# A change to a kernel

A Trainium2 kernel in raw Bass. Each change is traced through the code before it is run; then its result is given, and at the end why.

## The inputs

From the reference program:

~~~python
D_MODEL = 1024
BATCH = 1
SEQ = 1024
DEPTH = 1
MIX_WIDTH = D_MODEL
C_CONV = MIX_WIDTH // 2
CONV_HEADS = 8
C_POOL = MIX_WIDTH - C_CONV
POOL_WINDOWS = (2, 4, 8, 16)
N_POOL_GROUPS = len(POOL_WINDOWS)
POOL_GROUP = C_POOL // N_POOL_GROUPS
CONV_K = 31
D_FF = ((8 * D_MODEL // 3 + 255) // 256) * 256
D_PLE = 256
EPS = 1e-6
kernel_name = "hybrid_conformer_conv_multiscale_pool_block"
_drawn_inputs = setup_inputs
def setup_inputs(seed: int = 0) -> dict:
    key = jax.random.key(seed)
    ks = jax.random.split(key, 20)
    L, D = DEPTH, D_MODEL
    n = lambda k, shape, fan: jax.random.normal(k, shape, jnp.float32) * (fan ** -0.5)
    gain = lambda k, shape: 1.0 + 0.05 * jax.random.normal(k, shape, jnp.float32)
    return {
        "x": jax.random.normal(ks[0], (BATCH, SEQ, D), jnp.float32),
        "p": jax.random.normal(ks[1], (DEPTH, BATCH, SEQ, D_PLE), jnp.float32),
        "g_mix": gain(ks[2], (L, D)),
        "w_in": n(ks[3], (L, D, 2 * C_CONV + C_POOL), D),
        "conv_w": n(ks[4], (L, CONV_K, C_CONV), CONV_K),
        "conv_b": 0.02 * jax.random.normal(ks[5], (L, C_CONV), jnp.float32),
        "ln_g": gain(ks[6], (L, C_CONV)),
        "ln_b": 0.02 * jax.random.normal(ks[7], (L, C_CONV), jnp.float32),
        "pool_w": n(ks[8], (L, N_POOL_GROUPS, POOL_GROUP, POOL_GROUP), POOL_GROUP),
        "pool_scale": gain(ks[9], (L, C_POOL)),
        "w_out": n(ks[10], (L, MIX_WIDTH, D), MIX_WIDTH),
        "g_ffn": gain(ks[11], (L, D)),
        "w_gate_up": n(ks[12], (L, D, 2 * D_FF), D),
        "w_down": n(ks[13], (L, D_FF, D), D_FF),
        "g_ple_gate": gain(ks[14], (L, D)),
        "w_ple_gate": n(ks[15], (L, D, D), D),
        "w_ple_up": n(ks[16], (L, D_PLE, D), D_PLE),
        "g_ple_post": gain(ks[17], (L, D)),
        "g_final": gain(ks[18], (D,)),
    }
def setup_inputs(seed=0):
    import zlib
    import numpy as np
    out = dict(_drawn_inputs(seed))
    spreads = {}
    factors = {'conv_b': 3.937, 'ln_b': 8.0, 'g_ple_gate': 8.0, 'g_ple_post': 3.139}
    for name, (base, spread) in spreads.items():
        noise = np.random.default_rng([zlib.crc32(name.encode()), seed]).standard_normal(out[name].shape)
        drawn = base * np.exp(spread * noise) if base else spread * noise
        out[name] = __import__('jax').numpy.asarray(drawn.astype(out[name].dtype))
    for name, factor in factors.items():
        out[name] = (out[name] * factor).astype(out[name].dtype)
    return out
~~~

## The kernel

This version passes the check below. Parts that the changes do not touch are left out, as marked.

~~~python
import math
from contextlib import ExitStack
import numpy as np
import concourse.bass as bass
from concourse import mybir
F32, F32R, BF16 = mybir.dt.float32, mybir.dt.float32r, mybir.dt.bfloat16
ALU, ACT = mybir.AluOpType, mybir.ActivationFunctionType
P = 128
EPS = 1e-6
BANK = 512
HEADPAD = 16
DMA = 16
def hybrid_block(nc, x, p, g_mix, w_in, conv_w, conv_b, ln_g, ln_b, pool_w, pool_scale, w_out,
                 g_ffn, w_gate_up, w_down, g_ple_gate, w_ple_gate, w_ple_up, g_ple_post,
                 g_final, out):
    SEQ, D = x.shape[1], x.shape[2]
    C = conv_w.shape[2]
    TAPS = conv_w.shape[1]
    GROUPS = pool_w.shape[1]
    F = w_down.shape[1]
    DP = p.shape[3]
    TT = SEQ // P
# ... lines 23 to 26 left out
    HT = TT // HALVES
    NCH = F // (2 * P)
    QUADS = F // P
    PAIRS = QUADS // 2
# ... lines 31 to 41 left out
    w_pg_v = w_ple_gate[0].rearrange("(k p) n -> p k n", p=P)
# ... lines 43 to 46 left out
    with ExitStack() as ctx:
# ... lines 48 to 53 left out
        def over(name, shape, of, skip=0, dt=F32):
            return nc.alloc_sbuf_tensor_at(name, shape, dt, offset=place[of] + skip)
        def sem(name):
            return ctx.enter_context(nc.semaphore(name))
# ... lines 58 to 67 left out
        raw = sb("raw", [P, 4, 1024])
        raw_b = sb("raw_b", [P, 2, 1024])
        wide = sb("wide", [P, 4, SEQ + HEADPAD])
        scr = sb("scr", [P, 3, 1024])
        gain = sb("gain", [P, D])
        junk = sb("junk", [P, 1024], BF16)
# ... lines 74 to 79 left out
        pw_raw = sb("pw_raw", [P, GROUPS * P])
        neg_half = sb("neg_half", [P, 1])
        ss = sb("ss", [P, 5 * TT + 3])
# ... lines 83 to 88 left out
        gtmp = over("gtmp", [P, 8, BANK], "resid")
        s4 = over("s4", [P, 4, BANK], "resid", u_bytes)
        in_s = over("in_s", [P, 4, BANK], "resid", u_bytes)
        wa_hi = over("wa_hi", [P, 2, BANK], "resid", u_bytes + 8192, F32R)
        wa_lo = over("wa_lo", [P, 2, BANK], "resid", u_bytes + 12288, F32R)
        wc_hi = over("wc_hi", [P, 3, BANK], "scr", 0, F32R)
        wc_lo = over("wc_lo", [P, 3, BANK], "scr", 6144, F32R)
        keep = over("keep", [P, 32, BANK], "act_hi")
        ring_hi = [over(f"ring_hi{e}", [P, 2, BANK], "raw_b" if e == 2 else "wide", 8192 * (e % 2), F32R)
                   for e in range(3)]
        ring_lo = [over(f"ring_lo{e}", [P, 2, BANK], "raw_b" if e == 2 else "wide", 8192 * (e % 2) + 4096, F32R)
                   for e in range(3)]
# ... lines 101 to 110 stand in the diff
        def s1(m):
            return (gain[:, 0:BANK] if m == 3 else scr[:, 2, 0:BANK]).rearrange("p (k s) -> p k s", k=4)
        def a21(m):
            return (gain[:, BANK:2 * BANK] if m == 3 else scr[:, 2, BANK:2 * BANK]).rearrange("p (k s) -> p k s", k=4)
# ... lines 115 to 120 left out
        def pair(b):
            return ps[:, b:b + 2, :].rearrange("p a b -> p (a b)")
# ... lines 123 to 125 left out
        gain_ok = sem("gain_ok")
# ... lines 127 to 132 left out
        gfin_in = sem("gfin_in")
# ... lines 134 to 137 left out
        ss_ok = sem("ss_ok")
        ms_ok = sem("ms_ok")
# ... lines 140 to 155 left out
        e_sq = sem("e_sq")
# ... lines 157 to 188 left out
        fa_lo = sem("fa_lo")
# ... lines 190 to 192 left out
        fs4_ok = sem("fs4_ok")
# ... lines 194 to 210 left out
        d_mm = sem("d_mm")
# ... lines 212 to 225 left out
        ab_in = [sem(f"ab_in{j}") for j in range(6)]
        et_ok = sem("et_ok")
        e_hi = sem("e_hi")
        e_lo = sem("e_lo")
# ... lines 230 to 237 stand in the diff
        rows_done = sem("rows_done")
        rows_added = sem("rows_added")
        pg_hi = sem("pg_hi")
        pg_lo = sem("pg_lo")
# ... lines 242 to 246 left out
        fin_ok = sem("fin_ok")
        fin_act_ok = sem("fin_act_ok")
        xg_ok = sem("xg_ok")
# ... lines 250 to 276 left out
        def x_tile(t, norm):
            return xres[:, (t, t % 4, EVEN_ODD[t])[min(norm, 2)], :]
        HEAD = ((0, 1), (0, 2), (1, 1), (1, 2), (0, 6), (0, 5), (0, 7), (0, 3), (0, 4),
                (1, 6), (1, 5), (1, 7), (1, 3), (1, 4))
        ORDER = HEAD + tuple((q, i) for q in range(2, QUADS) for i in (1, 2, 6, 5, 7, 3, 4))
# ... lines 282 to 307 left out
        STEPS = 7 * PAIRS
        def e_step(n):
            return n // PAIRS, E_ORDER[n // PAIRS], n % PAIRS
        def t_count(n):
            pi, i, j = e_step(n)
            return sum(PAIRS for k in E_ORDER[:pi] if k in (5, 6, 7, 4)) + j
        def a_slot(n):
            s = n % 6
            return raw[:, s, 0:BANK] if s < 4 else keep[:, 23 + 4 * (s - 4), :]
        def b_slot(n):
            s = n % 6
            return raw[:, s, BANK:2 * BANK] if s < 4 else keep[:, 25 + 4 * (s - 4), :]
        def b2_slot(n):
            pi, i, j = e_step(n)
            c = (j if i == 5 else PAIRS + j) % 3
            return keep[:, 31, :] if c == 2 else gain[:, c * BANK:(c + 1) * BANK]
        def loads_of(n):
            return sum(3 if e_step(k)[1] in E_B2 else 2 for k in range(n % 6, n + 1, 6))
# ... lines 326 to 337 stand in the diff
        def xg_place(t):
            first = 1 + 4 * (t % 2)
            return keep[:, first:first + 3:2, :]
# ... lines 341 to 346 left out
        FA, FS = 3 * HT, HT
# ... lines 348 to 356 left out
            return w[:, first + k // 2, (k % 2) * BANK:(k % 2 + 1) * BANK]
        def pg_hi_form(i, k):
            if i in (1, 2):
# ... lines 360 to 382 stand in the diff
            return at.rearrange("p (k s) -> p k s", k=4)
# ... lines 384 to 390 stand in the diff
        def cols_stripe(w, m):
            return w[:, m, :].rearrange("p (k n) -> p k n", k=KD)
        block = ctx.enter_context(nc.Block())
        @block.sync
        def _(sp):
            def load_gain(g):
                sp.dma_start(gain[:, :], g.partition_broadcast(P)).then_inc(gain_in, DMA)
            def load_cols(view, lo, hi):
                for j, first in enumerate((lo, hi)):
                    sp.dma_start(raw[:, 2 * j:2 * j + 2, :].rearrange("p a (b n) -> p (a b) n", n=256),
                                 view[:, :, bass.ds(first, 256)]).then_inc(raw_in[j], DMA)
            def load_stripe(j, half, signal):
                first = j * C + half * P
                piece = raw[:, 2 * j:2 * j + 2, :].rearrange("p a (b n) -> p (a b) n", n=256)
                sp.dma_start(piece[:, :, half * P:(half + 1) * P], w_in_v[:, :, first:first + P]).then_inc(signal[j], DMA)
            def load_rows(j, rows):
                sp.dma_start(raw[:, 2 * j:2 * j + 2, :], rows).then_inc(raw_in[j], DMA)
# ... lines 408 to 410 left out
            sp.dma_start(raw_b[0:1, 0, :], g_mix).then_inc(gain_in, DMA)
# ... lines 412 to 418 left out
            sp.dma_start(scr[0:TAPS, 2, 0:C], conv_w[0]).then_inc(const_in, DMA)
# ... lines 420 to 430 left out
            sp.dma_start(raw_b[:, :, :].rearrange("p a (t d) -> p (a t) d", d=DP), p_v).then_inc(rawb_in, DMA)
# ... lines 432 to 436 left out
            sp.dma_start(raw_b[:, :, :], w_pu_v).then_inc(rawb_in, DMA)
# ... lines 438 to 440 left out
            for t in range(TT):
# ... lines 442 to 445 left out
                sp.dma_start(e_dram[t], raw_b[:, t % 2, :]).then_inc(e_stored[t % 2], DMA)
# ... lines 447 to 473 left out
            def load_step(n):
# ... lines 475 to 477 left out
                elif n >= 4:
                    sp.wait_ge(d_mm, len(ORDER))
                if j == 0:
                    sp.wait_ge(in_stored[E_FORM[i]], DMA * PAIRS)
# ... lines 482 to 484 left out
                if i in E_B2:
                    f, d = E_B2[i]
                    if i == 7 or j >= 3:
                        sp.wait_ge(et_ok, t_count(n) - 2 if j >= 3 else PAIRS - 2 + j)
# ... lines 489 to 508 left out
            store_pair(PAIRS - 1)
            for n in range(6, STEPS):
                load_step(n)
                if n in X_LOAD:
                    t = X_LOAD[n]
                    if t == 0:
                        for form in range(7):
                            sp.wait_ge(in_stored[form], DMA * PAIRS)
# ... lines 517 to 526 stand in the diff
                sp.wait_ge(fin_ok, t + 1)
                sp.dma_start(out_v[EVEN_ODD[t]], x_tile(t, 3)).then_inc(out_stored[t % 2], DMA)
            def next_e(t):
# ... lines 530 to 533 left out
            sp.dma_start(raw_b[:, 0, :], g_ple_post[0].partition_broadcast(P)).then_inc(gfin_in, DMA)
            load_e(1)
            sp.dma_start(raw_b[:, 1, :], g_final.partition_broadcast(P)).then_inc(gfin_in, DMA)
# ... lines 537 to 549 left out
            sp.wait_ge(fin_ok, TT)
            sp.dma_start(out_v[EVEN_ODD[t]][:, C0], x_tile(t, 3)[:, C0]).then_inc(out_stored[1], DMA)
# ... lines 552 to 554 left out
        def _(pool):
            def rms(n, ready, ms_done, done, k_ready, k=None):
# ... lines 557 to 561 left out
                pool.tensor_tensor(rs[:, n:n + 1], ss[:, n:n + 1], neg_half[:, :], ALU.pow).then_inc(done, 1)
            def lo(dst, src, hi, done):
                pool.tensor_tensor(dst, src, hi.bitcast(F32), ALU.subtract).then_inc(done, 1)
# ... lines 565 to 572 left out
            pool.memset(raw_b[0:1, 1, 0:P], 1.0).then_inc(ident_ok, 1)
# ... lines 574 to 592 left out
            def gate_u(n):
# ... lines 594 to 596 left out
                pool.tensor_tensor(u, u, sigmoid_b(n), ALU.mult).then_inc(u_ok, 1)
            def sum_taps(j):
                pool.wait_ge(taps_in, j + 1)
                if j < KC:
                    pool.tensor_tensor(scr[:, 2, :], scr[:, 2, :], wide[:, 0, HEADPAD:], ALU.add).then_inc(taps_more, 1)
                    pool.wait_ge(taps_more, j)
                pool.tensor_tensor(gain[:, :], gain[:, :], scr[:, 2, :], ALU.add).then_inc(taps_sum, 1)
# ... lines 604 to 637 left out
            def window(s):
# ... lines 639 to 641 left out
                for j in range(g + 1):
# ... lines 643 to 646 left out
                    pool.tensor_tensor(dst[:, HEADPAD:], src[:, HEADPAD:],
                                       src[:, HEADPAD - sh:HEADPAD + SEQ - sh], ALU.add).then_inc(win_step, 1)
# ... lines 649 to 653 left out
                pool.tensor_tensor(first, first, head[:, g, 0:2 << g], ALU.mult).then_inc(head_ok, 1)
# ... lines 655 to 729 left out
            def e_rms(t):
                rms(4 * TT + t, e_sq, e_ms, e_rs, t + 1)
            def times_post(t):
                pool.wait_ge(e_sq, t + 1)
                if t == 0:
# ... lines 735 to 752 stand in the diff
                rms(3 * TT + t, ss_ok, ms_ok, rs_ok, 3 * TT + t + 1)
# ... lines 754 to 768 stand in the diff
                norm_4(2 * m + 1)
                e_post(2 * m + 3)
# ... lines 771 to 787 stand in the diff
        def _(act):
            def copy(dst, src, done, scale=1.0):
                act.activation(dst, src, ACT.Copy, scale=scale).then_inc(done, 1)
            def split_cols(m, raw_count, dst=ws_hi, at=None, signal=None):
                act.wait_ge((signal or raw_in)[m % 2], raw_count)
                copy(cols_stripe(dst, m if at is None else at), cols_of(raw, m), w_hi)
            def split_row(r, dst, raw_count):
                act.wait_ge(raw_in[r // 2], raw_count)
                copy(dst, raw[:, r, :], w_hi)
            def square(t, norm):
                n = norm * TT + t
                if n:
                    act.wait_ge(ss_ok, n)
                act.activation(junk[:, :], x_tile(t, norm), ACT.Square, accum_out=ss[:, n:n + 1]).then_inc(ss_ok, 1)
            def turned_hi(t, norm):
                n = norm * TT + t
                for j in range(2):
                    act.wait_ge(turned, 2 * n + j + 1)
                    copy(act_hi[:, 4 * j:4 * j + 4, t * P:(t + 1) * P],
# ... lines 807 to 837 left out
            def copy_p(k):
# ... lines 839 to 841 left out
                act.activation(wide[:, 1, HEADPAD:], pair(6), ACT.Copy).then_inc(p_copied, 1)
# ... lines 843 to 908 left out
            def scale_shift(n):
# ... lines 910 to 914 left out
                act.activation(ps[:, b, :], ps[:, b, :], ACT.Identity, bias=lnb[:, c:c + 1],
                               scale=lng[:, c:c + 1]).then_inc(y_ok, 1)
# ... lines 917 to 996 left out
            def hi_b(q):
                act.wait_ge(gu_in[q % 2], 2 * DMA * (q // 2 + 1))
                if q >= 2:
                    act.wait_ge(d_mm, d_done(q - 2, 2))
# ... lines 1001 to 1006 left out
            def hi_t12(q):
                act.wait_ge(t12_ok, 2 * q + 2)
                if q:
                    act.wait_ge(d_mm, d_done(q - 1, 5))
# ... lines 1011 to 1013 left out
            def hi_t34(q):
                act.wait_ge(t34_ok, 2 * q + 2)
                if q:
                    act.wait_ge(d_mm, d_done(q - 1, 4))
# ... lines 1018 to 1020 left out
            def hi_b22(q):
                if q:
                    act.wait_ge(d_mm, d_done(q - 1, 3))
# ... lines 1024 to 1031 left out
            def copy_p1(q):
                act.wait_ge(d_mm, d_done(q, 1))
# ... lines 1034 to 1038 left out
            def copy_u2(q):
                act.wait_ge(d_mm, d_done(q, 6))
# ... lines 1041 to 1045 left out
            def copy_p5(q):
                act.wait_ge(d_mm, d_done(q, 5))
# ... lines 1048 to 1058 left out
            def sigmoid_1(q):
                act.wait_ge(d_mm, d_done(q, 4))
# ... lines 1061 to 1065 left out
            def step_hi(n):
# ... lines 1067 to 1070 left out
                elif n == 2:
                    act.wait_ge(t12_lo, QUADS)
                    act.wait_ge(t34_lo, QUADS)
                else:
                    act.wait_ge(fs34_lo, 2)
                copy(ring_hi[n % 3][:, 0, :], a_slot(n), e_hi)
# ... lines 1077 to 1099 stand in the diff
                act.wait_ge(rs_ok, n + 1)
                if t >= 2:
                    act.wait_ge(turned, 2 * n - 2)
                else:
                    act.wait_ge(et_ok, 3 * PAIRS + 2 * (t + 1))
                copy(xg_place(t), x_tile(t, 2).rearrange("p (a n) -> p a n", a=2), xn_ok, scale=rs[:, n:n + 1])
            def even_high(m):
                n = 2 * TT + 2 * m
                for j in range(2):
# ... lines 1109 to 1111 left out
                    else:
                        act.wait_ge(et_ok, 3 * PAIRS + 6 + 2 * j)
                    copy(x_form(1 + j, 0), quarter(2 + j), fa_hi)
            def a21_copy(m):
                act.wait_ge(turned, 2 * (2 * TT + 2 * m + 1) + 1)
                act.wait_ge(fs1_ok, FS + m)
                act.wait_ge(fs3_ok, FS + m)
                copy(g_a21, quarter(odd_bank(m)), a21_ok)
            def odd_high(m):
                act.wait_ge(turned, 2 * (2 * TT + 2 * m + 1) + 2)
                if m:
                    act.wait_ge(pg_mm, 7 * m)
                    act.wait_ge(fs1_ok, FS + m + 1)
# ... lines 1125 to 1127 left out
            def sum_high(m, i):
                ready, done = {6: (fs2_ok, fs2_hi), 5: (fs1_ok, fs1_hi), 7: (fs3_ok, fs34_hi), 3: (fs4_ok, fs34_hi)}[i]
                act.wait_ge(ready, FS + m + 1)
# ... lines 1131 to 1156 left out
            def square_e(t, squares):
                act.wait_ge(e_in[t % 3], DMA * (t // 3 + 1))
                if t:
                    act.wait_ge(e_sq, t)
                act.wait_ge(ss_ok, squares)
                act.activation(junk[:, :], e_place(t), ACT.Square,
                               accum_out=ss[:, 4 * TT + t:4 * TT + t + 1]).then_inc(e_sq, 1)
# ... lines 1164 to 1166 left out
            def square_half(t, c, at, count):
                act.wait_ge(ss_ok, count - 1)
                act.activation(junk[:, c], x_tile(t, 3)[:, c], ACT.Square, accum_out=ss[:, at:at + 1],
                               scale=D ** -0.5).then_inc(ss_ok, 1)
# ... lines 1171 to 1194 left out
            for i in (7, 3):
                act.wait_ge(fs4_ok, 4)
# ... lines 1197 to 1213 left out
                    hi_b22(q + 1)
            for n in range(3):
                step_hi(n)
# ... lines 1217 to 1224 stand in the diff
                    t = n - 6 * PAIRS - 3
                    act.wait_ge(ed_ok, 21 + t)
                    square(t, 2)
                if n in (6 * PAIRS + 5, 6 * PAIRS + 6):
                    gate_norm(n - 6 * PAIRS - 5)
                if n == 6 * PAIRS + 8:
                    even_high(0)
            def square_odd(t):
                act.wait_ge(ed_ok, 25 + t - 4)
                square(t, 2)
# ... lines 1235 to 1241 left out
            square_odd(4)
# ... lines 1243 to 1245 left out
            sigmoid(0, c11_ok, QUADS + 1)
            even_high(1)
            gate_p5(0)
# ... lines 1249 to 1267 stand in the diff
                square_out(2 * m - 2)
                gate_norm(2 * m + 2)
                square_out(2 * m - 1)
# ... lines 1271 to 1276 left out
                square_e(2 * m + 1, 3 * TT + 2 * m)
# ... lines 1278 to 1281 left out
                square_e(2 * m + 2, 3 * TT + 2 * m)
            m, t = PAIRS_G - 1, TT - 1
            sigmoid_21(m - 1, C0)
            odd_high(m)
            act.wait_ge(e_sq, 2 * m + 1)
            gate_p1(m)
            square_out(t - 3)
# ... lines 1289 to 1294 stand in the diff
            act.wait_ge(e_sq, TT)
            act.wait_ge(res_ok, t)
            square_half(t - 1, C0, 4 * TT - 2, 3 * TT + 7)
            sigmoid(1, c12_ok, QUADS + m + 1)
            act.wait_ge(res_ok, t + 1)
            square_half(t, C1, 4 * TT - 1, 3 * TT + 8)
# ... lines 1301 to 1303 left out
            square_half(t - 1, C1, 5 * TT, 3 * TT + 9)
# ... lines 1305 to 1309 left out
            act.wait_ge(xg_ok, 1)
            last = raw[:, 2, C0]
            act.activation(last, last, ACT.Copy, scale=rs[:, 4 * TT - 1:4 * TT]).then_inc(fin_act_ok, 1)
            act.wait_ge(fin_act_ok, 1)
            act.dma_start(out_v[EVEN_ODD[t]][:, C1], last).then_inc(out_stored[1], DMA)
        @block.tensor
        def _(pe):
# ... lines 1317 to 1340 left out
            def turn(t, norm):
                n = norm * TT + t
                pe.wait_ge(xn_ok, n + 1)
                for j in range(2):
                    if norm == 0 and t >= 2:
                        pe.wait_ge(act_lo_ok, 2 * n + j - 3)
                    if norm == 1 and t >= 2:
                        if t % 2:
                            pe.wait_ge(fa_lo, 3 * (t // 2))
                        else:
                            pe.wait_ge(fs4_ok, t // 2)
                    if norm == 2 and j == 0:
                        if t < 2:
                            pe.wait_ge(ed_ok, 24 + 2 * t)
                        elif t % 2 == 0:
                            pe.wait_ge(fs4_ok, FS + t // 2)
                            pe.wait_ge(fa_lo, FA + 3 * (t // 2) - 1)
                        elif t == 3:
                            pe.wait_ge(ed_ok, 28)
                        else:
                            pe.wait_ge(fa_lo, FA + 3 * (t // 2))
# ... lines 1362 to 1372 left out
            for d in range(2):
                last = pe.matmul(ps[:, 2 + d, :], raw_b[0:1, 1, 0:P], raw_b[0:1, 0, d * BANK:(d + 1) * BANK],
                                 start=True, stop=True)
                last.then_inc(gain_ok, 1)
# ... lines 1377 to 1404 left out
            pe.wait_ge(gain_ok, 3)
# ... lines 1406 to 1563 left out
            def quad_part(q, i):
# ... lines 1565 to 1567 left out
                if i == 1:
                    pe.wait_ge(fa_lo, 11)
# ... lines 1570 to 1591 left out
                if i == 4:
                    pe.wait_ge(fa_lo, 12)
# ... lines 1594 to 1604 left out
                last.then_inc(d_mm, 1)
# ... lines 1606 to 1630 left out
            def gate_part(m, i):
# ... lines 1632 to 1652 left out
                if i == 4:
                    pe.wait_ge(fa_lo, FA + 3 * m + 3)
# ... lines 1655 to 1660 left out
            pe.wait_ge(pg_lo, len(PG_ORDER))
# ... lines 1662 to 1674 left out
        def _(dve):
            def lo(dst, src, hi, done):
                dve.tensor_tensor(dst, src, hi.bitcast(F32), ALU.subtract).then_inc(done, 1)
# ... lines 1678 to 1684 left out
            def normed(t, norm, gains):
                n = norm * TT + t
                if n == 0:
                    dve.wait_ge(gain_ok, 1)
                elif n == 5:
                    dve.wait_ge(gain_ok, 3)
# ... lines 1691 to 1695 left out
                for c in (slice(0, BANK), slice(BANK, D)) if n == 0 else (slice(0, D),):
                    if n == 0 and c.start:
                        dve.wait_ge(gain_ok, 2)
# ... lines 1699 to 1740 left out
            def convolve(j, between):
# ... lines 1742 to 1749 left out
                for n, k in enumerate(range(OWN[j], TAPS)):
# ... lines 1751 to 1753 left out
                    dve.scalar_tensor_tensor(out=conv_c if k == last_odd else acc,
# ... lines 1755 to 1757 left out
                                             op0=ALU.mult, op1=ALU.add).then_inc(taps_done, 1)
# ... lines 1759 to 1761 left out
                dve.tensor_tensor(conv_c, even, conv_c, ALU.add).then_inc(taps_done, 1)
            def ln_stats(tiles):
# ... lines 1764 to 1769 left out
                for t in tiles:
                    dve.wait_ge(mv_ok, t + 1)
                    dve.tensor_scalar(mv[:, t, 1:2], mv[:, t, 1:2], EPS, None, ALU.add).then_inc(var_ok, 1)
            def ln_scale(tiles):
                for t in tiles:
                    dve.wait_ge(lrs_ok, t + 1)
                    dve.tensor_scalar(conv_o[:, :, t * P:(t + 1) * P],
                                      ps[:, LN_BANK[t // HT][t % HT], :].rearrange("p (c s) -> p c s", c=KC),
                                      mv[:, t, 0:1], lrs[:, t:t + 1], ALU.subtract, ALU.mult).then_inc(n_ok, 1)
            def silu(n):
                y = ps[:, SILU_BANK[n], :]
                dve.wait_ge(y_ok, n + 1)
                dve.tensor_tensor(y, y, sig_place(n), ALU.mult).then_inc(silu_ok, 1)
# ... lines 1783 to 1794 left out
            def add_x(t):
                dve.wait_ge(x_in[t], 2 * DMA)
                if t >= 4:
                    dve.wait_ge(x1_stored[t % 4], DMA)
                    dve.wait_ge(ss_ok, TT + t - 3)
# ... lines 1800 to 1842 left out
            def pair_forms(m):
# ... lines 1844 to 1847 left out
                dve.tensor_tensor(s3[:, :, cols], quarter(0), a21(m), ALU.subtract).then_inc(fs3_ok, 1)
# ... lines 1849 to 1851 left out
                dve.tensor_tensor(s1(m), quarter(5), a21(m), ALU.add).then_inc(fs1_ok, 1)
                dve.wait_ge(fs1_ok, m + 1)
                dve.tensor_tensor(s2[:, :, cols], s1(m), quarter(0), ALU.subtract).then_inc(fs2_ok, 1)
                dve.wait_ge(fs2_ok, m + 1)
                dve.tensor_tensor(s4[:, :, cols], quarter(1), s2[:, :, cols], ALU.subtract).then_inc(fs4_ok, 1)
# ... lines 1857 to 1882 left out
            def c11(q):
                dve.wait_ge(p1_ok, q + 1)
                dve.wait_ge(d_mm, d_done(q, 2))
                dve.tensor_tensor(gtmp[:, q % 2, :], ps[:, Z_BANK[q % 2], :], gtmp[:, q % 2, :], ALU.add)\
                   .then_inc(c11_ok, 1)
            def gs_0(q):
                dve.wait_ge(sig0_ok, q + 1)
                dve.tensor_tensor(gate_place(q, 0), gtmp[:, q % 2, :], gate_place(q, 0), ALU.mult).then_inc(gs0_ok, 1)
            def c22(q):
                dve.wait_ge(p5_ok, q + 1)
                dve.wait_ge(d_mm, d_done(q, 7))
                dve.tensor_tensor(gtmp[:, 3, :], ps[:, X_BANK[q % 2], :], gtmp[:, 3, :], ALU.add).then_inc(c22_ok, 1)
            def in_0(q):
                dve.wait_ge(u2_ok, q + 1)
                dve.wait_ge(d_mm, d_done(q, 3))
                dve.tensor_tensor(gtmp[:, 2, :], ps[:, Z_BANK[q % 2], :], gtmp[:, 2, :], ALU.add).then_inc(c12_ok, 1)
                dve.wait_ge(c12_ok, q + 1)
                dve.wait_ge(gs0_ok, q + 1)
                dve.tensor_tensor(gate_place(q, 0), gate_place(q, 0), gtmp[:, 2, :], ALU.mult).then_inc(in0_ok, 1)
            def in_1(q):
# ... lines 1903 to 1907 left out
                dve.tensor_tensor(gate_place(q, 1), gate_place(q, 1), gtmp[:, 3, :], ALU.mult).then_inc(in1_ok, 1)
            def in_forms(j):
# ... lines 1910 to 1917 left out
                dve.tensor_tensor(in_s[:, 0, :], a21_, a22, ALU.add).then_inc(in_s_ok, 1)
                dve.tensor_tensor(in_s[:, 2, :], a11, a21_, ALU.subtract).then_inc(in_s_ok, 1)
                dve.wait_ge(in_s_ok, 4 * j + 1)
                dve.tensor_tensor(in_s[:, 1, :], in_s[:, 0, :], a11, ALU.subtract).then_inc(in_s_ok, 1)
                dve.wait_ge(in_s_ok, 4 * j + 3)
                dve.tensor_tensor(in_s[:, 3, :], a12, in_s[:, 1, :], ALU.subtract).then_inc(in_s_ok, 1)
# ... lines 1924 to 1968 left out
            def step_t(n):
                pi, i, j = e_step(n)
                dve.wait_ge(ab_in[n % 6], DMA * loads_of(n))
                if n == PAIRS:
# ... lines 1973 to 1985 stand in the diff
                dve.wait_ge(e_hi, 2 * n + 1)
                lo(ring_lo[n % 3][:, 0, :], a_slot(n), ring_hi[n % 3][:, 0, :], e_lo)
                dve.wait_ge(e_hi, 2 * n + 2)
                lo(ring_lo[n % 3][:, 1, :], b_source(n), ring_hi[n % 3][:, 1, :], e_lo)
            def step_sum(pi, m):
# ... lines 1991 to 1993 left out
                dve.wait_ge(ed_mm, 4 * (PAIRS * (pi + 1) - 1) + m + 1)
# ... lines 1995 to 1997 left out
                dve.tensor_tensor(x_, x_, ps[:, E_BANKS[E_SET[pi]][m], :], ALU.add).then_inc(ed_ok, 1)
            def even_low(m):
                for j in range(2):
                    dve.wait_ge(fa_hi, FA + 3 * m + j + 1)
                    lo(x_form(1 + j, 1), quarter(2 + j), x_form(1 + j, 0), fa_lo)
# ... lines 2003 to 2005 left out
            in_forms(PAIRS - 1)
            for n in range(3, STEPS):
                pi, i, j = e_step(n)
# ... lines 2009 to 2014 stand in the diff
                if pi and first_sum <= j < first_sum + 4:
                    step_sum(pi - 1, j - first_sum)
                if n == 6 * PAIRS + 9:
# ... lines 2018 to 2020 left out
            def sums(m):
                b = odd_bank(m)
                dve.wait_ge(a21_ok, FS + m + 1)
# ... lines 2024 to 2027 left out
                dve.tensor_tensor(x_sum(7), quarter(2), g_a21, ALU.subtract).then_inc(fs3_ok, 1)
                dve.wait_ge(turned, 2 * (2 * TT + 2 * m + 1) + 2)
                if m == 0:
                    dve.wait_ge(fa_hi, FA + 3)
                dve.wait_ge(fs1_lo, FS + m)
                dve.tensor_tensor(x_sum(5), quarter(b + 1), g_a21, ALU.add).then_inc(fs1_ok, 1)
                dve.wait_ge(fs1_ok, FS + m + 1)
                dve.wait_ge(fs2_lo, 2 + m)
                dve.tensor_tensor(x_sum(6), x_sum(5), quarter(2), ALU.subtract).then_inc(fs2_ok, 1)
            def last_sum(m):
                dve.wait_ge(fs2_ok, FS + m + 1)
                dve.tensor_tensor(x_sum(3), quarter(3), x_sum(6), ALU.subtract).then_inc(fs4_ok, 1)
# ... lines 2040 to 2044 left out
            def odd_low(m):
                dve.wait_ge(fa_hi, FA + 3 * m + 3)
                lo(x_form(4, 1), quarter(odd_bank(m) + 1), x_form(4, 0), fa_lo)
            def gate_11(m):
                dve.wait_ge(p1_ok, QUADS + m + 1)
                dve.wait_ge(pg_mm, g_done(m, 2))
                dve.tensor_tensor(ftmp[:, 0, :], ps[:, gz(m), :], ftmp[:, 0, :], ALU.add).then_inc(c11_ok, 1)
            def gate_22(m):
                dve.wait_ge(p5_ok, QUADS + m + 1)
                dve.wait_ge(pg_mm, g_done(m, 7))
                dve.tensor_tensor(ftmp[:, 3, :], ps[:, gx(m), :], ftmp[:, 3, :], ALU.add).then_inc(c22_ok, 1)
            def gate_12(m):
                dve.wait_ge(u2_ok, QUADS + m + 1)
                dve.wait_ge(pg_mm, g_done(m, 3))
                dve.tensor_tensor(ftmp[:, 1, :], ps[:, gz(m), :], ftmp[:, 1, :], ALU.add).then_inc(c12_ok, 1)
            def gated(t, gates, n, c=slice(0, D)):
                g, x_ = gate_row(t)[:, c], x_tile(t, 3)[:, c]
# ... lines 2062 to 2064 left out
                dve.scalar_tensor_tensor(out=g, in0=g, scalar=rs[:, 4 * TT + t:4 * TT + t + 1],
                                         in1=e_place(t)[:, c], op0=ALU.mult, op1=ALU.mult).then_inc(ge_ok, 1)
                dve.wait_ge(ge_ok, n)
                dve.tensor_tensor(x_, x_, g, ALU.add).then_inc(res_ok, 1)
            def final(t, c=slice(0, D)):
                dve.wait_ge(rs_ok, 3 * TT + t + 1)
                if t == 0:
# ... lines 2072 to 2078 stand in the diff
            sum_low(0, 5)
            gate_11(0)
            sum_low(0, 7)
# ... lines 2082 to 2114 left out
            final(t - 2)
            gated(t - 1, 4 * m + 1, t, C0)
            gate_22(m)
# ... lines 2118 to 2124 stand in the diff
            final(t - 1)
            final(t, C0)
INPUTS = ["x", "p", "g_mix", "w_in", "conv_w", "conv_b", "ln_g", "ln_b", "pool_w", "pool_scale", "w_out",
# ... lines 2128 to 2140 left out
~~~

## The check

Each version is built for the chip and then run in the instruction-level simulator with its race detector on. The run must end, and the outputs must be finite and agree with the reference within bounds. A version can fail by a data race, a semaphore race, a deadlock, NaN or inf, wrong values, a read of memory that it has not written, or a refusal by the build. The simulator fills memory that was never written with NaN and refuses most reads of bytes that still belong to an earlier tile.

## Change 1, to the kernel above

~~~diff
--- before.py
+++ after.py
@@ -101,10 +101,10 @@
         spare = over("spare", [P, 32, BANK], "act_hi", 0, F32R)
         ws_raw = over("ws_raw", [P, 4, 1024], "ws_lo")
         bs_raw = over("bs_raw", [P, 4, 1024], "bs_lo")
-        t4_hi = over("t4_hi", [P, 4, BANK], "scr", 0, F32R)
-        t4_lo01 = over("t4_lo01", [P, 2, BANK], "scr", 8192, F32R)
-        t4_lo2 = over("t4_lo2", [P, BANK], "pw_raw", 0, F32R)
-        t4_lo3 = over("t4_lo3", [P, BANK], "gain", 0, F32R)
+        t4_scr = over("t4_scr", [P, 6, BANK], "scr", 0, F32R)
+        t4_pw = over("t4_pw", [P, BANK], "pw_raw", 0, F32R)
+        t4_gain = over("t4_gain", [P, 2, BANK], "gain", 0, F32R)
+        junk_f = over("junk_f", [P, BANK], "junk")
         ftmp = over("ftmp", [P, 8, BANK], "wide")
         a22_form = over("a22_form", [P, 2, BANK], "wide", 8192, F32R)
         gcol = cvec[:, 4 * KC:4 * KC + KD]
@@ -230,8 +230,7 @@
         ed_mm = sem("ed_mm")
         ed_ok = sem("ed_ok")
         pg_in = sem("pg_in")
-        pg_t12 = sem("pg_t12")
-        pg_t34 = sem("pg_t34")
+        pg_diff = sem("pg_diff")
         pg_scaled = sem("pg_scaled")
         const_mm = sem("const_mm")
         const_ok = sem("const_ok")
@@ -326,12 +325,19 @@
         def b_source(n):
             pi, i, j = e_step(n)
             return keep[:, 2 * j + 1, :] if i in (5, 6) else b_slot(n)
-        PG_ORDER = tuple((i, k) for k in range(4) for i in (1, 2, 3, 5, 6, 7)) + tuple((4, k) for k in range(4))
-        PG_SCALE = {28: 0, 35: 1, 42: 2, 58: 3}
-        PG_STEP = {29: (0,), 30: (1,), 31: (2,), 32: (3,), 33: (4, 5), 36: (6,), 37: (7,), 38: (8,), 39: (9,),
-                   40: (10, 11), 43: (12, 13), 44: (14,), 45: (15,), 46: (16,), 51: (17,), 59: (18,), 60: (19,),
-                   61: (20,), 62: (21, 22), 63: (23, 24), 64: (25, 26), 65: (27,)}
-        PG_LOAD = {28: 0, 29: 1, 38: 2, 39: 3, 45: 4, 46: 5, 61: 6, 62: 7}
+        PG_ORDER = tuple((i, k) for k in range(3) for i in (1, 2, 3, 5, 6, 7)) + ((4, 0),) + \
+            tuple((i, 3) for i in (1, 2, 3, 5, 6, 7)) + tuple((4, k) for k in range(1, 4))
+        PG_LOAD = {24: 0, 25: 1, 27: 2, 37: 3, 41: 4, 45: 5, 48: 6, 58: 7}
+        PG_SCALE = {28: (0, 1), 35: (2,), 37: (3,), 44: (4,), 45: (5,), 57: (6,), 58: (7,)}
+        PG_DIFF = {29: 0, 30: 1, 32: 2, 33: 3, 36: 4, 37: 5, 39: 6, 40: 7, 45: 8, 46: 9, 52: 10, 55: 11,
+                   58: 12, 59: 13, 61: 14, 62: 15}
+        PG_STEP = {30: (0,), 32: (1,), 33: (2, 3), 34: (4, 5), 37: (6,), 39: (7,), 40: (8, 9), 41: (10,), 42: (11,),
+                   50: (12,), 52: (13,), 53: (14,), 54: (15,), 55: (16,), 56: (17, 18), 59: (19,), 61: (20,),
+                   62: (21, 22), 63: (23,), 64: (24,), 69: (25,), 70: (26,), 71: (27,)}
+        def pg_rows_read(k, r):
+            return (6 * k + (k == 3) + (1 if r == 0 else 3), 4 * k + (2 if r == 0 else 4))
+        def pg_row(k, r):
+            return scr[:, (2 * k + r) % 3, :]
         X_LOAD = {9: 0, 10: 2, 12: 4, 14: 6, 22: 1, 23: 3, 24: 5, 26: 7}
         def xn_place(n):
             return scr[:, n % 2, :]
@@ -360,23 +366,23 @@
                 return row_part(ws_hi, 2 * (i - 1), k)
             if i in (6, 5):
                 return row_part(bs_hi, 2 * (6 - i), k)
-            return t4_hi[:, k, :] if i == 4 else spare[:, 4 * k + (16 if i == 3 else 0), :]
+            return t4_scr[:, (4, 0, 1, 2)[k], :] if i == 4 else spare[:, 4 * k + (16 if i == 3 else 0), :]
         def pg_lo_form(i, k):
             if i in (1, 2):
                 return row_part(ws_lo, 2 * (i - 1), k)
             if i in (6, 5):
                 return row_part(bs_lo, 2 * (6 - i), k)
             if i == 4:
-                return t4_lo01[:, k, :] if k < 2 else t4_lo2[:, :] if k == 2 else t4_lo3[:, :]
+                return t4_scr[:, 5, :] if k == 0 else t4_pw[:, :] if k == 1 else t4_gain[:, k - 2, :]
             return spare[:, 4 * k + 2 + (16 if i == 3 else 0), :]
         def pg_raw_form(i, k):
             if i in (1, 2, 3):
-                return scr[:, min(i - 1, 1), (BANK if i == 3 else 0):(2 * BANK if i == 3 else BANK)]
+                return pg_row(k, min(i - 1, 1))[:, (BANK if i == 3 else 0):(2 * BANK if i == 3 else BANK)]
             if i in (6, 5):
                 return row_part(bs_raw, 2 * (6 - i), k)
             if i == 7:
                 return keep[:, 4 * k + 2, :]
-            return scr[:, 2, k * BANK:(k + 1) * BANK] if k < 2 else pw_raw[:, :] if k == 2 else gain[:, 0:BANK]
+            return junk_f[:, :] if k == 0 else pw_raw[:, :] if k == 1 else gain[:, (k - 2) * BANK:(k - 1) * BANK]
         def x_form(i, low):
             at = a22_form[:, low, :] if i == 4 else \
                 spare[:, {1: (9, 11), 2: (13, 15), 6: (17, 19), 5: (21, 31), 7: (27, 29), 3: (23, 25)}[i][low], :]
@@ -384,7 +390,7 @@
         def x_sum(i):
             at = ftmp[:, 6 if i == 5 else 7, :] if i in (5, 6) else raw[:, 3, (0 if i == 7 else BANK):(BANK if i == 7 else D)]
             return at.rearrange("p (k s) -> p k s", k=4)
-        g_a21 = gain[:, BANK:2 * BANK].rearrange("p (k s) -> p k s", k=4)
+        g_a21 = scr[:, 1, BANK:2 * BANK].rearrange("p (k s) -> p k s", k=4)
         def gate_row(t):
             return ftmp[:, 2 * (t % 2):2 * (t % 2) + 2, :].rearrange("p a n -> p (a n)")
         C0, C1, CA, CB = slice(0, BANK), slice(BANK, D), slice(0, BANK // 2), slice(BANK // 2, BANK)
@@ -517,10 +523,11 @@
                     sp.dma_start(xres[:, t, :], x1_dram[t]).then_inc(x_in[t], DMA)
                 if n in PG_LOAD:
                     k, r = divmod(PG_LOAD[n], 2)
-                    if k and r == 0:
-                        sp.wait_ge(pg_lo, 6 * (k - 1) + 3)
-                        sp.wait_ge(pg_t34, 2 * k)
-                    sp.dma_start(scr[:, r, :], w_pg_v[:, k + 4 * r, :]).then_inc(pg_in, DMA)
+                    if PG_LOAD[n] >= 3:
+                        low, diff = pg_rows_read(*divmod(PG_LOAD[n] - 3, 2))
+                        sp.wait_ge(pg_lo, low)
+                        sp.wait_ge(pg_diff, diff)
+                    sp.dma_start(pg_row(k, r), w_pg_v[:, k + 4 * r, :]).then_inc(pg_in, DMA)
             def load_e(t):
                 sp.dma_start(e_place(t), e_dram[EVEN_ODD[t]]).then_inc(e_in[t % 3], DMA)
             def store_out(t):
@@ -735,18 +742,6 @@
                     pool.wait_ge(gfin_in, 2 * DMA)
                 e = e_place(t)
                 pool.tensor_tensor(e, e, raw_b[:, 0, :], ALU.mult).then_inc(eg_ok, 1)
-            def gate_weights(k):
-                pool.wait_ge(pg_scaled, 2 * (k + 1))
-                if k == 0:
-                    pool.wait_ge(d_mm, len(ORDER))
-                if k == 3:
-                    pool.wait_ge(et_ok, 3 * PAIRS)
-                pool.tensor_tensor(pg_raw_form(5, k), scr[:, 0, C1], scr[:, 0, C0], ALU.subtract).then_inc(pg_t12, 1)
-                pool.tensor_tensor(pg_raw_form(7, k), scr[:, 1, C1], scr[:, 0, C1], ALU.subtract).then_inc(pg_t34, 1)
-                pool.wait_ge(pg_t12, 2 * k + 1)
-                pool.tensor_tensor(pg_raw_form(6, k), scr[:, 1, C1], pg_raw_form(5, k), ALU.subtract).then_inc(pg_t12, 1)
-                pool.wait_ge(pg_t12, 2 * k + 2)
-                pool.tensor_tensor(pg_raw_form(4, k), scr[:, 1, C0], pg_raw_form(6, k), ALU.subtract).then_inc(pg_t34, 1)
             def norm_3(t):
                 rms(2 * TT + t, ss_ok, ms_ok, rs_ok, 2 * TT + t + 1)
             def norm_4(t):
@@ -754,15 +749,13 @@
             def e_post(t):
                 e_rms(t)
                 times_post(t)
-            for k in range(4):
-                gate_weights(k)
             for t in range(5):
                 norm_3(t)
             e_post(0)
             e_post(1)
             norm_3(5)
+            norm_3(6)
             e_post(2)
-            norm_3(6)
             norm_3(7)
             for m in range(3):
                 norm_4(2 * m)
@@ -771,17 +764,16 @@
                 if m < 2:
                     e_post(2 * m + 4)
             n6, n7, p6, p7 = 4 * TT - 2, 4 * TT - 1, 5 * TT, 5 * TT + 1
+            pool.wait_ge(ss_ok, 3 * TT + 8)
+            pool.tensor_scalar(ss[:, n7:n7 + 1], ss[:, n7:n7 + 1], EPS, None, ALU.add).then_inc(ms_ok, 1)
             pool.wait_ge(ss_ok, 3 * TT + 9)
             pool.tensor_scalar(ss[:, n6:n6 + 1], ss[:, n6:n6 + 1], ss[:, p6:p6 + 1], EPS, ALU.add, ALU.add)\
                 .then_inc(ms_ok, 1)
-            pool.wait_ge(ms_ok, 3 * TT + 7)
+            pool.wait_ge(ms_ok, 3 * TT + 8)
             pool.tensor_tensor(rs[:, n6:n6 + 1], ss[:, n6:n6 + 1], neg_half[:, :], ALU.pow).then_inc(rs_ok, 1)
-            pool.wait_ge(ss_ok, 3 * TT + 10)
-            pool.tensor_scalar(ss[:, n7:n7 + 1], ss[:, n7:n7 + 1], ss[:, p7:p7 + 1], EPS, ALU.add, ALU.add)\
+            pool.wait_ge(ss_ok, 3 * TT + 11)
+            pool.tensor_scalar(ss[:, n7:n7 + 1], ss[:, p7 + 1:p7 + 2], ss[:, p7:p7 + 1], ss[:, n7:n7 + 1], ALU.add, ALU.add)\
                 .then_inc(ms_ok, 1)
-            pool.wait_ge(ms_ok, 3 * TT + 8)
-            pool.wait_ge(ss_ok, 3 * TT + 11)
-            pool.tensor_tensor(ss[:, n7:n7 + 1], ss[:, n7:n7 + 1], ss[:, p7 + 1:p7 + 2], ALU.add).then_inc(ms_ok, 1)
             pool.wait_ge(ms_ok, 3 * TT + 9)
             pool.tensor_tensor(rs[:, n7:n7 + 1], ss[:, n7:n7 + 1], neg_half[:, :], ALU.pow).then_inc(rs_ok, 1)
         @block.scalar
@@ -1077,23 +1069,22 @@
                 if i in (5, 6, 7, 4):
                     act.wait_ge(et_ok, t_count(n) + 1)
                 copy(ring_hi[n % 3][:, 1, :], b_source(n), e_hi)
-            def pg_scale(k):
-                act.wait_ge(pg_in, 2 * DMA * (k + 1))
-                for r in range(2):
-                    copy(scr[:, r, :], scr[:, r, :], pg_scaled, scale=gcol[:, k + 4 * r:k + 4 * r + 1])
+            def pg_scale(n):
+                k, r = divmod(n, 2)
+                act.wait_ge(pg_in, DMA * (n + 1))
+                copy(pg_row(k, r), pg_row(k, r), pg_scaled, scale=gcol[:, k + 4 * r:k + 4 * r + 1])
             def pg_high(n):
                 i, k = PG_ORDER[n]
                 if i in (1, 2, 3):
-                    act.wait_ge(pg_scaled, 2 * (k + 1))
-                elif i in (5, 6):
-                    act.wait_ge(pg_t12, 2 * k + (1 if i == 5 else 2))
+                    act.wait_ge(pg_scaled, 2 * k + (1 if i == 1 else 2))
                 else:
-                    act.wait_ge(pg_t34, 2 * k + (1 if i == 7 else 2))
+                    act.wait_ge(pg_diff, 4 * k + {5: 1, 7: 2, 6: 3, 4: 4}[i])
                 if n == 2:
                     act.wait_ge(d_mm, len(ORDER))
                 if i == 4:
-                    act.wait_ge(pg_lo, 21)
-                    act.wait_ge(pg_t34, 8)
+                    low, diff = pg_rows_read(2 if k == 0 else 3, 0 if k in (1, 2) else 1)
+                    act.wait_ge(pg_lo, low)
+                    act.wait_ge(pg_diff, diff)
                 copy(pg_hi_form(i, k), pg_raw_form(i, k), pg_hi)
             def gate_norm(t):
                 n = 2 * TT + t
@@ -1217,8 +1208,8 @@
             sigmoid_1(QUADS - 1)
             for n in range(3, STEPS):
                 step_hi(n)
-                if n in PG_SCALE:
-                    pg_scale(PG_SCALE[n])
+                for k in PG_SCALE.get(n, ()):
+                    pg_scale(k)
                 for k in PG_STEP.get(n, ()):
                     pg_high(k)
                 if n - 6 * PAIRS in range(3, 7):
@@ -1249,19 +1240,18 @@
             square_e(0, 2 * TT + 5)
             a21_copy(1)
             square_e(1, 2 * TT + 5)
+            act.wait_ge(e_sq, 2)
+            square_odd(5)
             sigmoid(3, c22_ok, QUADS + 1)
             for i in (6, 5, 7, 3):
                 sum_high(1, i)
+            square_odd(6)
             sigmoid(1, c12_ok, QUADS + 1)
-            act.wait_ge(e_sq, 2)
-            square_odd(5)
-            square_e(2, 2 * TT + 6)
+            square_e(2, 2 * TT + 7)
             for m in range(1, PAIRS_G - 1):
                 sigmoid_21(m - 1, C0)
                 odd_high(m)
                 act.wait_ge(e_sq, 2 * m + 1)
-                if m == 1:
-                    square_odd(6)
                 gate_p1(m)
                 if m == 1:
                     square_odd(7)
@@ -1289,6 +1279,10 @@
             square_out(t - 2)
             gate_u2(m)
             square_e(t, 3 * TT + 6)
+            act.wait_ge(fa_lo, FA + 3 * m + 2)
+            act.wait_ge(fs4_ok, FS + m + 1)
+            act.wait_ge(gfin_in, 2 * DMA)
+            copy(pair(2), raw_b[:, 1, :], gain_ok)
             sigmoid(0, c11_ok, QUADS + m + 1)
             gate_p5(m)
             sigmoid(3, c22_ok, QUADS + m + 1)
@@ -1973,13 +1967,24 @@
                     dve.wait_ge(d_mm, len(ORDER))
                 other = b2_slot(n) if i in E_B2 else keep[:, 2 * j + 1, :]
                 dve.tensor_tensor(b_source(n), b_slot(n), other, ALU.subtract).then_inc(et_ok, 1)
+            def pg_difference(n):
+                k, d = divmod(n, 4)
+                dve.wait_ge(pg_scaled, 2 * k + (1 if d == 0 else 2))
+                if n == 1:
+                    dve.wait_ge(d_mm, len(ORDER))
+                if d >= 2:
+                    dve.wait_ge(pg_diff, n - 1 if d == 2 else n)
+                if n == 11:
+                    dve.wait_ge(et_ok, 3 * PAIRS)
+                top, low = pg_row(k, 0), pg_row(k, 1)
+                i, a, b = ((5, top[:, C1], top[:, C0]), (7, low[:, C1], top[:, C1]),
+                           (6, low[:, C1], pg_raw_form(5, k)), (4, low[:, C0], pg_raw_form(6, k)))[d]
+                dve.tensor_tensor(pg_raw_form(i, k), a, b, ALU.subtract).then_inc(pg_diff, 1)
             def pg_low(n):
                 i, k = PG_ORDER[n]
                 dve.wait_ge(pg_hi, n + 1)
                 if i in (5, 6):
-                    dve.wait_ge(pg_t12, 2 * k + 2)
-                if i == 6:
-                    dve.wait_ge(pg_t34, 2 * k + 2)
+                    dve.wait_ge(pg_diff, 4 * k + (3 if i == 5 else 4))
                 lo(pg_lo_form(i, k), pg_raw_form(i, k), pg_hi_form(i, k), pg_lo)
             def step_lo(n):
                 pi, i, j = e_step(n)
@@ -2009,6 +2014,8 @@
                 step_lo(n)
                 if n + 2 < STEPS and E_ORDER[(n + 2) // PAIRS] in (5, 6, 7, 4):
                     step_t(n + 2)
+                if n in PG_DIFF:
+                    pg_difference(PG_DIFF[n])
                 for k in PG_STEP.get(n - 1, ()):
                     pg_low(k)
                 first_sum = 0 if pi == 6 else 3
@@ -2072,7 +2079,7 @@
                     dve.wait_ge(gfin_in, 2 * DMA)
                 x_ = x_tile(t, 3)[:, c]
                 dve.scalar_tensor_tensor(out=x_, in0=x_, scalar=rs[:, 3 * TT + t:3 * TT + t + 1],
-                                         in1=raw_b[:, 1, c], op0=ALU.mult, op1=ALU.mult).then_inc(fin_ok, 1)
+                                         in1=raw_b[:, 1, c] if t < TT - 2 else pair(2)[:, c], op0=ALU.mult, op1=ALU.mult).then_inc(fin_ok, 1)
             sums(0)
             last_sum(0)
             sum_low(0, 6)
@@ -2118,7 +2125,8 @@
             gated(t, 4 * m + 2, t + 1, C1)
             gate_12(m)
             dve.wait_ge(res_ok, t + 1)
-            dve.tensor_tensor(raw[:, 2, C0], x_tile(t, 3)[:, C1], raw_b[:, 1, C1], ALU.mult).then_inc(xg_ok, 1)
+            dve.wait_ge(gain_ok, 4)
+            dve.tensor_tensor(raw[:, 2, C0], x_tile(t, 3)[:, C1], pair(2)[:, C1], ALU.mult).then_inc(xg_ok, 1)
             gated(t - 1, 4 * m + 3, t + 2, C1)
             gated(t, 4 * m + 4, t + 3, CA)
             gated(t, 4 * m + 5, t + 4, CB)
~~~

### Trace

1. Hunks in order.
- Overlays: `t4_hi`/`t4_lo*` become `t4_scr` (6×2048 B over scr), `t4_pw`, `t4_gain` (both gain halves) and `junk_f` (2048 B over junk).
- Semaphores: `pg_t12`/`pg_t34` become `pg_diff`.
- Schedule: new `PG_ORDER`, `PG_LOAD`, `PG_SCALE`, `PG_DIFF`, `PG_STEP`; rows rotate over three scr rows.
- Forms: places for form 4, `pg_row` as raw source; `g_a21` moves to scr row 1, second half.
- Sync: each row load waits for the readers of load n-3.
- Pool: `gate_weights` removed; norm order and the tail of ss/rs changed.
- Scalar: `pg_scale` per row, new waits in `pg_high`, `square_odd` moved, new PSUM copy to `pair(2)` on `gain_ok`.
- Vector: `pg_difference`, `pg_low` waits, `final` and `xg_ok` read `pair(2)`.

2. Sizes. F = 2816, so QUADS = 22, PAIRS = 11, STEPS = 77, TT = 8. `t4_scr` is 6×2048 = 12288 B and scr is 3×1024×4 = 12288 B. `junk_f` is 512×4 = 2048 B and junk is 1024×2 = 2048 B. `t4_gain` is 4096 B, as is gain. All fit.

3. `PG_ORDER`: indices 0-5, 6-11, 12-17 are k = 0, 1, 2; 18 is (4,0); 19-24 are k = 3; 25-27 are (4,1..3). `pg_rows_read(k, 0)` gives 6k+1 (20 for k = 3) and diff 4k+2; row r = 1 gives 6k+3 (22 for k = 3) and diff 4k+4. The top row is read by form 1 and differences 0 and 1; the low row by forms 2, 3 and differences 1, 2, 3. The counts match the readers.

4. Can the sync engine block on its own future? Load 3 at step 37 needs pg_lo 1 and pg_diff 2, issued by vector steps 31 and 30. Load 5 at 45 needs pg_lo 7 (step 38) and diff 6 (step 37). Load 7 at 58 needs pg_lo 13 (step 51) and diff 10 (step 46). All lie before the load's own step, so no cycle.

5. Can vector block on itself? `pg_low(3)` at step 34 needs pg_diff 3, issued at 32; `pg_low(16)` at 56 needs 12, issued at 55; `pg_low(23)` at 64 needs 16, issued at 62. Difference 11 at step 55 needs `et_ok` 33. The passing version had scalar step 62 depending on a Pool wait for the same 33, at which point vector can have issued `step_t(64)` at most. So forms 5, 6 and 7 cannot occupy steps 55-65 and the 33rd `step_t` lies at step 54 or earlier. Vector has issued it by loop step 52. Closed.

6. Scratch reuse. (4,0) writes scr row 2 after pg_lo 15 and diff 12; its last occupant was row (2,1), slot 5 % 3 = 2. (4,1) and (4,2) write row 0 after 20 and 14, (4,3) writes row 1 after 22 and 16. `g_a21` uses the second half of row 1, written after scalar passed those waits at step 71. Form 4 low for k = 2, 3 overwrites its raw bytes in place. Closed.

7. `junk_f`: difference 3 writes it at step 33, read by `pg_high(18)` and `pg_low(18)`. The next `square` on junk is at step 69, after `pg_high(25)` waited for `pg_lo` 20, which covers low 18. Earlier squares reach vector through `ss_ok`, Pool and `rs_ok`. Closed.

8. Row loads and their completion. Every one ends in `.then_inc(pg_in, DMA)` on one semaphore. The old wait was `pg_in, 2 * DMA * (k + 1)`, and the next pair was issued only after `pg_lo` and `pg_t34` of the previous pair, so at each wait nothing beyond the awaited pair could have been issued. The new wait is `act.wait_ge(pg_in, DMA * (n + 1))`, one row at a time.
Question: can another load be in flight at that wait? The first three loads go out at sync steps 24, 25 and 27; the guard is `if PG_LOAD[n] >= 3`, so loads 1 and 2 wait for no earlier load. The sync queue runs ahead of scalar, which reaches `pg_scale(0)` at step 28. So loads 0, 1 and 2 may be outstanding together before scalar waits for 16.

9. By hand: load 0 writes scr row 0, load 1 row 1, load 2 row 2. The Trainium skill's DMA page states that a DMA's increment of 16 is up to 16 separate +1 posts from engines that finish independently, and that two DMAs in flight on one semaphore let a wait for 16·(k+1) pass before DMA k has landed. A value of 16 can be 10 from load 0 and 6 from load 1. If nothing else held it back, `copy(pg_row(0, 0), pg_row(0, 0), pg_scaled, ...)` would then read and overwrite row 0 while it is still being written. The wait for 32 in `pg_scale(1)` would then have the same fault with load 2 outstanding.

10. Does something else order load 1 after load 0? Between them stand `load_step(25)` and its waits, which concern the ring of a and b slots; the printed lines contain no wait on `pg_in` by sync. The same page says sharing a queue does not order completions. A later instance: `pg_scale(2)` at step 35 waits for 48, while load 3 needs only diff 2, which needs only scales 0 and 1; sync may therefore issue load 3 before that wait is met. The suspicion stays open. The rest of the kernel rotates semaphores for streams with several in flight (`ab_in` six, `e_in[t % 3]`, `out_stored[t % 2]`), which fits the same rule.

11. Remaining places. Pool tail: `ms_ok` reaches 30 after six norms, 31 for n7, 32 for n6, and the wait 3·8+8 = 32 covers both; the n7 sum reads its own cell after that. `square_e(2, 23)` follows seven norm-2 squares. `gain_ok` reaches 4 by the scalar copy after three earlier increments; `final(6)` follows the wait for 4, and each instruction has one PSUM tensor input. Whether banks 2 and 3 are idle at the copy rests on left-out lines; its waits for `fa_lo` and `fs4_ok` are the printed protection.

12. Forecast: the layouts, the row-reuse counts and the in-order schedules hold. The fault is the `pg_in` semaphore: waits for 16, 32 and 48 can be met by increments of different loads. It is present at the first `pg_scale`, before any other new access. A semaphore race is expected to be reported first; the data hazard on the scr row is its consequence.

Verdict before the run: it fails with a semaphore race (chance of passing: 14 in 100).

### Result

The version failed with a semaphore race.

~~~text
SemaphoreRace: Activation (I-2531) waits for semaphore $237 pg_in >= 64, which can be met by SP (I-620) (incremented it to 64) and also by SP (I-635) (incremented it to 80): on hardware the wait may pass after either.
~~~

## Trying a fix

Steps 8 to 10 found this. The wait for 64 is `pg_scale(3)`; 64 and 80 are loads 3 and 4, and load 4 needs only `pg_lo` 3 and `pg_diff` 4. Each row load must follow the earlier completions; a wait in sync orders all eight without new semaphores.

~~~diff
--- before.py
+++ after.py
@@ -524,4 +524,6 @@
                 if n in PG_LOAD:
                     k, r = divmod(PG_LOAD[n], 2)
+                    if PG_LOAD[n]:
+                        sp.wait_ge(pg_in, DMA * PG_LOAD[n])
                     if PG_LOAD[n] >= 3:
                         low, diff = pg_rows_read(*divmod(PG_LOAD[n] - 3, 2))
~~~

Before load n only n loads have been issued, so the new wait for 16n has one meaning. Every later increment is then ordered after those that `pg_scale(n - 1)` counts. The wait needs only earlier transfers to land, so it adds no deadlock. The remaining risk is a second fault hidden by this one, chiefly the copy into `pair(2)` or the moved squares, whose surroundings are partly left out. Chance of passing: 77 in 100.

The patched version passed the check.

The pass confirms that ordering the row loads removes the `pg_in` race; the patched version was not run on a chip. It cures the fault with more order than needed. "Each row load must follow the earlier completions" is a sufficient order for one semaphore with a wait per row; following the scale that waits for them would imply it too. With a semaphore for each of the three scr rows it would not be needed, because load n's guards already put it behind `pg_scale(n - 3)`, the previous wait on that row's semaphore. The patch gives up the overlap between row loads, and sync's later work waits too. The pass shows no second fault.

## Why change 1 failed

For a wait for at least a count, an uncounted increment is safe when it is ordered after the wait, or after the increments that the wait counted. It can race when it is ordered after neither. The Trainium skill's DMA page adds the chip's side, as step 9 says: `pg_scale(3)` could scale row 0 before its load has landed (not run).

Before the change, the guards on `pg_lo` and `pg_t34` also put each later pair behind the previous pair's wait.

The trace in hindsight. Steps 8 to 10 decided it: one semaphore, several row loads in flight, a wait per row. Step 10 is inexact: "load 3 needs only diff 2"; its guard also needs `pg_lo` 1, as step 4 says. Step 12 expected the first `pg_scale`, "waits for 16, 32 and 48"; the reported wait is a later one, and the trace never names its pair of loads. Why the earlier waits were not the ones reported is not shown. Step 5 rested on the left-out `E_ORDER`, step 10 on the left-out waits of `load_step`. Step 11 left banks 2 and 3 open; the patched version keeps that copy and passes the simulator's check.

To carry over. When a change makes a per-pair DMA wait into a per-row wait on one semaphore, check whether each later load is ordered after the earlier wait or after the completions it counts, not only whether its guard protects the buffer being refilled.
